# A change to a kernel

A Trainium2 kernel in raw Bass. Each change is traced through the code before it is run; then its result is given, and at the end why.

## The inputs

From the reference program:

~~~python
D_MODEL = 1024
BATCH = 1
SEQ = 256
DEPTH = 1
ATTN_HEADS = 8
HEAD_DIM = D_MODEL // 16
ATTN_WIDTH = ATTN_HEADS * HEAD_DIM
ROPE_DIM = HEAD_DIM // 4
ROPE_THETA = 500000.0
MOBA_BLOCK = 256
MOBA_TOP_K = 3
QUERY_CHUNK = 64
POOL_WINDOWS = (2, 4, 8, 16)
POOL_GROUPS = len(POOL_WINDOWS)
POOL_WIDTH = D_MODEL // 2
POOL_GROUP_DIM = POOL_WIDTH // POOL_GROUPS
N_BRANCHES = 2
IN_WIDTH = 3 * ATTN_WIDTH + POOL_WIDTH + N_BRANCHES * D_MODEL
D_FF = 2816
CONV_WIDTH = 3
EPS = 1e-6
NEG_INF = -1e30
MIX_WIDTH = D_MODEL
CONV_CH = MIX_WIDTH // 2
RWKV_CH = MIX_WIDTH - CONV_CH
RWKV_HEAD = 64
RWKV_HEADS = RWKV_CH // RWKV_HEAD
CONV_WIDTH_2 = 31
LORA_W = 64
LORA_A = 64
LORA_G = 128
RWKV_PROJ = 3 * RWKV_CH + LORA_W + LORA_A + LORA_G
IN_PROJ = 2 * CONV_CH + RWKV_PROJ
RWKV_SPLITS = [RWKV_CH, 2 * RWKV_CH, 3 * RWKV_CH, 3 * RWKV_CH + LORA_W, 3 * RWKV_CH + LORA_W + LORA_A]
PEER_HEADS = 8
PEER_NKEYS = 128
PEER_EXPERTS = PEER_NKEYS * PEER_NKEYS
PEER_DQ = 256
def setup_inputs(seed=0):
    out = dict(first_inputs(seed))
    for name, value in second_inputs(seed + 1).items():
        if name != "x":
            out[name + "_2"] = value
    return out
def setup_inputs(seed=0):
    import zlib
    import numpy as np
    out = dict(_drawn_inputs(seed))
    spreads = {}
    factors = {'norm_mix_g': 4.576,
     'b_gate': 2.944,
     'q_norm_g': 8.0,
     'k_norm_g': 8.0,
     'norm_ffn_g': 3.805,
     'conv_b': 3.99,
     'ada_b_2': 3.942,
     'norm_mix_g_2': 7.234,
     'conv_dw_b_2': 64.0,
     'conv_ln_w_2': 64.0,
     'conv_ln_b_2': 64.0,
     'rwkv_w2_2': 35.688,
     'rwkv_a0_2': 5.326,
     'rwkv_k_k_2': 41.128,
     'rwkv_k_a_2': 5.36,
     'rwkv_gn_w_2': 64.0,
     'rwkv_gn_b_2': 64.0,
     'norm_ffn_g_2': 64.0,
     'final_g_2': 8.066,
     'conv_dw_w_2': 4.813,
     'rwkv_w0_2': 7.643,
     'peer_w_q_2': 8.0,
     'peer_sub_keys_2': 8.0,
     'peer_u_2': 8.0,
     'peer_v_2': 8.0}
    for name, (base, spread) in spreads.items():
        noise = np.random.default_rng([zlib.crc32(name.encode()), seed]).standard_normal(out[name].shape)
        drawn = base * np.exp(spread * noise) if base else spread * noise
        out[name] = __import__('jax').numpy.asarray(drawn.astype(out[name].dtype))
    for name, factor in factors.items():
        out[name] = (out[name] * factor).astype(out[name].dtype)
    return out
~~~

## The kernel

This version passes the check below. Parts that the changes do not touch are left out, as marked.

~~~python
from contextlib import ExitStack
import concourse.bass as bass
from concourse import mybir
F32 = mybir.dt.float32
F32R = mybir.dt.float32r
F16 = mybir.dt.float16
U32 = mybir.dt.uint32
ACT = mybir.ActivationFunctionType
ALU = mybir.AluOpType
AX = mybir.AxisListType.X
P = 128
TOK = 256
D = 1024
KT = D // P
# ... lines 15 to 23 left out
ADA = 6 * D // P
# ... lines 25 to 36 left out
ADA_EARLY, ADA_SLOTS = 16, 8
# ... lines 38 to 88 left out
    for s, step in enumerate(NEUMANN):
# ... lines 90 to 103 left out
class Chain:
    def __init__(self, eng, sem):
        self.eng, self.sem, self.n, self.i, self.per, self.n0 = eng, sem, 0, None, 0, 0
    def mark(self, ins):
        ins.then_inc(self.sem, 1)
        self.n += 1
    def wait(self):
        self.eng.wait_ge(self.sem, self.n if self.i is None else self.i * self.per + self.n)
    def after(self, ins):
        self.mark(ins)
        self.wait()
# ... lines 115 to 120 left out
def build(nc, ins, out):
    with ExitStack() as ctx:
# ... lines 123 to 129 left out
        bank = [ctx.enter_context(nc.psum_tensor(f"bank{b}", [P, 512], F32)) for b in range(8)]
# ... lines 131 to 137 left out
        with nc.sbuf_tensor("xres", [P, KT, TOK], F32) as xres:
# ... lines 139 to 148 left out
        arena = sb("arena", [P, 32768])
        i0T = sb("i0T", [P, TOK])
        def V(name, n=1, at=0):
            return vec[:, COL[name] + at:COL[name] + at + n]
        ident = kept[:, 0:128]
        ones = kept[:, 128:256]
# ... lines 155 to 166 left out
        def column(name, at, each, i):
# ... lines 168 to 171 left out
        A = Arena(NCONST - KEPT)
# ... lines 173 to 191 left out
        rstd = A(TOK)
# ... lines 193 to 223 left out
        B.at = max(B.at, PAST + 7 * 2048)
# ... lines 225 to 227 left out
        B.at = max(B.at, PAST + 9 * 2048)
# ... lines 229 to 243 left out
        HALF = [slice(0, 64), slice(64, 128)]
# ... lines 245 to 262 left out
        sq3, y3, rstd3 = tiles(arena[:, 8192:10240], 8), tiles(arena[:, 10240:12288], 8), arena[:, 12288:12544]
# ... lines 264 to 287 left out
        SPLIT = TOP_FIRST * TOK
        def h_chunk(n, i=0):
            lo = n < TOP_FIRST
            part = arena[:, 0:SPLIT] if lo else arena[:, SPLIT:]
# ... lines 292 to 294 left out
        def h_group(b, i, lo):
            each = (TOP_FIRST if lo else NKEY - TOP_FIRST) * 4
            at = (0 if lo else SPLIT) + b * each
            flat = arena[:, at:at + each] if isinstance(i, int) else arena[:, bass.ds(i * 2 * each + at, each)]
# ... lines 299 to 307 left out
        y_tok = tiles(arena[:, 8192:10240], 2, 1024)
        x_flat = xres[:].rearrange("p a b -> p (a b)")
        spill = ins["spill"]
        S = sem
# ... lines 312 to 316 left out
        def _(sp):
            def load(b, src, n, i=0, per=RING):
                if b >= RING:
                    sp.wait_ge(lo_ready, b - RING + 1 + per * i)
# ... lines 321 to 324 left out
                sp.dma_start(raw[:, b % RING], src).then_inc(landed[b % RING], 16)
            def load_all(b, src, n0, count):
                assert count % RING == 0
                with sp.Fori(0, count // RING) as i:
                    for p in range(RING):
                        load(b + p, src, 4 * i + (n0 + p), i)
            def ada_load(n):
                place, s, _ = ada_place(n)
                if ADA_RING <= n < ADA_EARLY:
                    sp.wait_ge(S("ada_used"), n - ADA_RING + 1)
                if n == ADA_EARLY:
                    sp.wait_ge(S("branch_lo"), 4)
                if n >= ADA_EARLY + ADA_SLOTS:
                    sp.wait_ge(S("ada_used"), n - ADA_SLOTS + 1)
                sp.dma_start(place, ins["ada"][n]).then_inc(ada_landed[s], 16)
            sp.dma_start(x_flat, xT).then_inc(S("x_landed"), 16)
            for b in range(W_OUT):
# ... lines 342 to 344 left out
                if 22 <= b < 22 + ADA_EARLY - ADA_RING:
                    ada_load(b - 22 + ADA_RING)
            for k in range(KT):
                load(W_OUT + k, ins["w_out"], k)
                if k >= 4:
                    ada_load(ADA_EARLY + k - 4)
# ... lines 351 to 356 left out
            for h in range(2):
                load(FFN + h, up, h)
                ada_load(ADA_EARLY + 4 + 2 * h)
                ada_load(ADA_EARLY + 5 + 2 * h)
            for q in range(1, NF):
                ffn_loads(q)
                n = ADA_EARLY + 8 + q - 1
                if n < ADA - 8:
                    ada_load(n)
                elif n < ADA - 4:
                    ada_load(ADA - 8 + 2 * (n - ADA + 8))
                    ada_load(ADA - 7 + 2 * (n - ADA + 8))
            load(MIX - 1, down, NF - 1)
            for n in range(22):
                load(MIX + n, ins["w_in2"], n if n < 10 else n + 4 if n < 18 else n - 8)
            for n in range(KT):
                load(W_OUT2 + n, ins["w_out2"], n)
# ... lines 374 to 382 stand in the diff
            def split(b, i=0, per=RING):
                if b >= CHUNKS:
                    return
                s = b % RING
# ... lines 387 to 394 left out
                        split(b + p + AHEAD, i)
            def square(k, dst):
                act.activation(dst[:, k], xres[:, k], ACT.Square).then_inc(S("norm_sq"), 1)
            def load_sqrt():
# ... lines 399 to 405 stand in the diff
                    if shift is None:
                        act.activation(x_hi[:, k], y_[:, k], ACT.Copy).then_inc(S("norm_hi"), 1)
                    else:
                        act.activation(x_hi[:, k], y_[:, k], ACT.Identity, bias=shift[:, k:k + 1])\
# ... lines 410 to 414 left out
            load_sqrt()
            rstd_, y_ = rstd, mixed
# ... lines 417 to 421 left out
            act.dma_start(arena[:, 0:NCONST - KEPT], consts[:, KEPT:NCONST]).then_inc(S("consts_landed"), 16)
            act.dma_start(wpool[:, :, :].rearrange("p a b -> p (a b)"), wpool_d).then_inc(S("table_landed"), 16)
            act.activation(csil[:, :], V("c_2", 8), ACT.Silu).then_inc(S("c_wide"), 1)
            act.wait_ge(S("c_wide"), 1)
            for k in range(KT):
                act.activation(c_wide[:, k], ones[:, 0:32], ACT.Copy, scale=csil[:, k:k + 1]).then_inc(S("c_wide"), 1)
# ... lines 428 to 430 left out
            def exps(h):
# ... lines 432 to 435 left out
                act.activation(pex[:, b, 0:128], sm[:, b, 0:128], ACT.Exp, bias=stats[:, 4 * b:4 * b + 1],
                               accum_out=stats[:, 4 * b + 2:4 * b + 3]).then_inc(S("p_exp"), 1)
                act.activation(pex[:, b, 128:384], sm[:, b, 128:384], ACT.Exp, bias=stats[:, 4 * b + 1:4 * b + 2],
# ... lines 439 to 445 left out
            def pool_taken(half):
                act.wait_ge(S("pool_mixed"), half + 1)
                for g in (2 * half, 2 * half + 1):
                    act.activation(pool_out[:, g], bank[6][:, (g % 2) * TOK:(g % 2) * TOK + TOK], ACT.Copy,
                                   scale=V("pool_scale", 1, g)).then_inc(S("pool_out"), 1)
            for j in range(32):
# ... lines 452 to 460 left out
                else:
                    m = act.activation(gates[:, j - 16], src, ACT.Identity, bias=V("b_gate", 1, j - 16))
# ... lines 463 to 466 left out
                if j == 8:
                    act.wait_ge(S("qk_ssq"), 1)
                    act.activation(qk_rstd, bank[2][:, 0:32], ACT.Sqrt, bias=V("eps"), scale=1.0 / 64).then_inc(S("qk_std"), 1)
# ... lines 470 to 506 left out
            load_sqrt()
            for k in range(KT):
                split(W_OUT + k + AHEAD)
                act.wait_ge(S("x_added"), k + 1)
# ... lines 511 to 513 left out
            def ffn_step(q, i=0):
                b = FFN + 3 * q - 1 if q else FFN
                for h in range(2):
# ... lines 517 to 522 left out
                    act.activation(cv[:, h], bank[h][:, 0:TOK], ACT.Identity, scale=column("conv_w", (2 * q + h) * 3 + 2, 24, i),
                                   bias=column("conv_b", 2 * q + h, 8, i)).then_inc(S("up_taken"), 1)
# ... lines 525 to 539 left out
            for k in range(KT):
                act.wait_ge(S("x_added"), KT + k // 2 + 1)
                square(k, sq3)
            rstd_, y_ = rstd3, y3
# ... lines 544 to 564 left out
            for f in range(4):
                half = slice((f % 2) * TOK, (f % 2) * TOK + TOK)
                act.activation(sw[:, f], bank[2 + f // 2][:, half], ACT.Sigmoid, bias=V("rwkv_w0_2", 1, f)).then_inc(S("decay"), 1)
            for f in range(4):
                half = slice((f % 2) * TOK, (f % 2) * TOK + TOK)
                act.activation(aa[:, f], bank[4 + f // 2][:, half], ACT.Sigmoid, bias=V("rwkv_a0_2", 1, f)).then_inc(S("rate"), 1)
# ... lines 571 to 579 left out
            act.activation(kk_rstd, bank[2][:, 0:16], ACT.Sqrt).then_inc(S("kk_norm"), 1)
# ... lines 581 to 584 left out
            act.activation(e2[:, :, :], cum[:, :, :], ACT.Exp, scale=LAMBDA).then_inc(S("e2"), 1)
            gate_part(13)
            act.wait_ge(S("cum"), 5)
            act.activation(sw[:, :, :], sw[:, :, :], ACT.Exp, scale=-LAMBDA).then_inc(S("e3"), 1)
# ... lines 589 to 596 left out
            def tap_pair(m):
# ... lines 598 to 600 left out
                for f in (2 * g, 2 * g + 1):
                    ins_ = act.activation(tap_product[:, 2 * (m % 3) + f % 2], cy[:, f, tap:tap + 256], ACT.Copy,
                                          scale=V("conv_dw_w_2", 1, 31 * f + tap))
# ... lines 604 to 638 left out
            act.activation(rstd2, bank[6][:, 0:TOK], ACT.Sqrt, bias=V("eps", 1, 2), scale=1.0 / 512).then_inc(S("ln_std"), 1)
# ... lines 640 to 643 left out
            for f in range(4):
                act.wait_ge(S("ln_y"), f + 1)
                act.activation(co[:, f], co[:, f], ACT.Silu, scale=V("conv_ln_w_2", 1, f), bias=V("conv_ln_b_2", 1, f))\
# ... lines 647 to 653 left out
            act.activation(y_rstd, bank[4][:, 0:16], ACT.Sqrt, bias=V("eps", 1, 1), scale=1.0 / 64).then_inc(S("y_std"), 1)
# ... lines 655 to 657 left out
            load_sqrt()
            for k in range(KT):
                split(W_OUT2 + k + AHEAD)
                act.wait_ge(S("x_added"), KT + 4 + k + 1)
# ... lines 662 to 687 left out
            def gates_in(g):
                act.wait_ge(S("hots_lo"), g + 1)
                for k in range(4):
                    m = act.activation(hot[:, g % 2, 0, k], hot[:, g % 2, 0, k], ACT.Copy, scale=gT[:, 4 * g + k:4 * g + k + 1])
# ... lines 692 to 737 left out
            for half in range(2):
                if half == 0:
                    act.wait_ge(S("bank_done"), 9)
# ... lines 741 to 751 stand in the diff
            own = Chain(dve, S("dve_step"))
            def split(b, i=0, per=RING):
                if b >= CHUNKS:
# ... lines 755 to 765 left out
            def sum_squares(n, s_):
                dve.wait_ge(S("norm_sq"), KT * (n + 1))
                for w in (4, 2, 1):
                    own.after(dve.tensor_tensor(s_[:, 0:w], s_[:, 0:w], s_[:, w:2 * w], ALU.add))
# ... lines 770 to 779 stand in the diff
                        continue
                    dve.wait_ge(S("norm_hi"), KT * n + k + 1)
                    if shift is None:
                        dve.tensor_tensor(x_lo[:, k], y_[:, k], x_hi[:, k].bitcast(F32), ALU.subtract)\
                           .then_inc(S("norm_lo"), 1)
                    else:
                        dve.scalar_tensor_tensor(x_lo[:, k], y_[:, k], shift[:, k:k + 1], x_hi[:, k].bitcast(F32),
                                                 ALU.add, ALU.subtract).then_inc(S("norm_lo"), 1)
            dve.memset(upool[:, :, 0:16], 0.0).then_inc(S("pads_zero"), 1)
            rstd_, y_ = rstd, mixed
            sum_squares(0, sq)
            split(0)
            norm(0, V("norm_mix_g", 8))
# ... lines 793 to 796 left out
            def normed(f):
                dve.wait_ge(S("qk_spread"), f + 1)
                for h, t in enumerate((f, 4 + f)):
                    m = dve.scalar_tensor_tensor(rs[:, t], qkv[:, t], V(("q_norm_g", "k_norm_g")[h]), bank[2 + f][:, h * TOK:h * TOK + TOK],
                                                 ALU.mult, ALU.mult)
                m.then_inc(S("qk_normed"), 1)
            def rotated(f):
                v = [x.rearrange("p (c f) t -> p f c t", c=2)[:, f] for x in (rt, rs, qkv[:, 0:8])]
                dve.wait_ge(S("qk_turned"), f + 1)
                own.mark(dve.tensor_tensor(v[0], bank[2 + f][:, :].rearrange("p (a t) -> p a t", a=2),
                                           sinb.broadcast_to([P, 2, TOK]), ALU.mult))
                own.after(dve.tensor_tensor(v[2], v[1], cosb.broadcast_to([P, 2, TOK]), ALU.mult))
                dve.tensor_tensor(v[2], v[2], v[0], ALU.add).then_inc(S("qk_rotated"), 1)
            def scores(h):
# ... lines 811 to 815 left out
                own.mark(dve.tensor_reduce(stats[:, 4 * b:4 * b + 1], sm[:, b, 0:128], AX, ALU.max))
# ... lines 817 to 819 left out
            def rows(h):
                b = h % 2
                dve.wait_ge(S("p_exp"), 2 * h + 2)
                own.after(dve.reciprocal(stats[:, 8 + 2 * b:10 + 2 * b], stats[:, 4 * b + 2:4 * b + 4]))
                own.mark(dve.tensor_scalar(pex[:, b, 0:128], pex[:, b, 0:128], stats[:, 8 + 2 * b:9 + 2 * b], None, ALU.mult))
# ... lines 825 to 843 left out
            def modulation_cols(g):
                dve.wait_ge(S("ada_turned"), g + 1)
                dve.tensor_tensor(mod[:, 8 * g:8 * g + 8], ada_bank(g)[:, 0:8], V("ada_b_2", 8, 8 * g), ALU.add)\
                   .then_inc(S("ada_read"), 1)
            dve.wait_ge(S("kept_landed"), 16)
            for e in range(2):
                own.mark(dve.tensor_tensor(pick[:, e:e + 1], ident[:, 32 * e:32 * e + 1], ident[:, 64 + 32 * e:65 + 32 * e], ALU.add))
            own.wait()
            dve.sem_inc(S("picks"), 1)
            for j in range(32):
# ... lines 854 to 859 left out
                if j == 9:
                    dve.wait_ge(S("qk_std"), 1)
                    dve.reciprocal(qk_rstd, qk_rstd).then_inc(S("qk_std"), 1)
# ... lines 863 to 896 left out
            own.wait()
            dve.sem_inc(S("mixed"), 1)
# ... lines 899 to 917 left out
            for k in range(KT):
                split(W_OUT + k + AHEAD)
                dve.wait_ge(chunk_used, W_OUT + k + 1)
                dve.tensor_tensor(xres[:, k], bank[k % 4][:, 0:TOK], xres[:, k], ALU.add).then_inc(S("x_added"), 1)
            dve.memset(upad[:, :, 0:2], 0.0).then_inc(S("pads_zero"), 1)
            dve.wait_ge(S("x_added"), KT)
            norm(1, V("norm_ffn_g", 8))
            def ffn_step(q, i=0):
                b = FFN + 3 * q - 1 if q else FFN
                for h in range(2):
# ... lines 928 to 932 left out
                    own.wait()
# ... lines 934 to 952 left out
            for n in range(4):
# ... lines 954 to 958 left out
                dve.tensor_tensor(xres[:, v], bank[4 + n][:, :].rearrange("p (a t) -> p a t", a=2), xres[:, v], ALU.add)\
                   .then_inc(S("x_added"), 1)
# ... lines 961 to 965 left out
            rstd_, y_ = rstd3, y3
# ... lines 967 to 969 left out
            dve.tensor_scalar(keep_mu, V("rwkv_mu_2", 14), -1.0, 1.0, ALU.mult, ALU.add).then_inc(S("pads_zero"), 1)
# ... lines 971 to 986 left out
            for f in range(4):
                dve.tensor_scalar(kk[:, f], xk[:, f], V("rwkv_k_k_2", 1, f), None, ALU.mult).then_inc(S("kk"), 1)
# ... lines 989 to 1003 left out
            own.wait()
# ... lines 1005 to 1008 left out
            dve.reciprocal(kk_rstd, kk_rstd).then_inc(S("kk_norm"), 1)
# ... lines 1010 to 1014 left out
            own.wait()
# ... lines 1016 to 1019 left out
            own.wait()
            dve.sem_inc(S("mixer_made"), 1)
# ... lines 1022 to 1030 left out
            dve.sem_inc(S("mixer_made"), 1)
            dve.wait_ge(S("gated"), 5)
            for n in range(4):
                dve.wait_ge(chunk_used, MIX + 14 + n + 1)
                own.after(dve.tensor_tensor(cy[:, n, 30:286], bank[n % 2][:, 0:TOK], sgb[:, n], ALU.mult))
                dve.sem_inc(S("conv_in"), 1)
# ... lines 1037 to 1047 left out
            own.wait()
            dve.sem_inc(S("mixer_made"), 1)
# ... lines 1050 to 1064 left out
            for n, (kind, dst) in enumerate(GRAM):
                for b in range(4):
# ... lines 1067 to 1071 left out
                    own.wait()
                    dve.sem_inc(S("gram_masked"), 1)
# ... lines 1074 to 1102 left out
            own.wait()
            dve.sem_inc(S("mixer_made"), 1)
# ... lines 1105 to 1127 left out
            own.wait()
# ... lines 1129 to 1134 left out
            for t in range(2):
                dve.wait_ge(S("sa_prod"), t + 1)
                for e in range(2):
                    half = (x.rearrange("p (f e i) -> p e f i", f=4, e=2)[:, e] for x in (sa[:, t], m2[:, t]))
# ... lines 1139 to 1154 left out
            dve.reciprocal(y_rstd, y_rstd).then_inc(S("y_std"), 1)
            own.wait()
# ... lines 1157 to 1168 left out
            for k in range(KT):
                split(W_OUT2 + k + AHEAD)
                dve.wait_ge(chunk_used, W_OUT2 + k + 1)
                dve.scalar_tensor_tensor(xres[:, k], bank[k % 4][:, 0:TOK], mod[:, 16 + k:17 + k], xres[:, k], ALU.mult, ALU.add)\
                   .then_inc(S("x_added"), 1)
            dve.wait_ge(S("x_added"), 2 * KT + 4)
# ... lines 1175 to 1195 left out
            dve.sem_inc(S("gate_made"), 1)
# ... lines 1197 to 1203 left out
            def pick_half(c, a, half):
                q = slice(64 * half, 64 * half + 64)
                at = poshl[:, c, a].rearrange("p h k -> p (h k)")[:, q].rearrange("p (q j) -> p q j", j=1).broadcast_to([P, 64, 16])
# ... lines 1207 to 1211 left out
                own.after(dve.tensor_tensor(grid, grid, from_.rearrange("p h (k j) -> p h k j", k=1).broadcast_to([P, 4, 16, 16]), ALU.mult))
# ... lines 1213 to 1215 left out
            pieces = [p for c in range(2) for a in range(2) for half in range(2) for p in (pick_half(c, a, half),)]
# ... lines 1217 to 1225 left out
            own.after(dve.reciprocal(gsum[:, :, :], gsum[:, :, :]))
            own.after(dve.scalar_tensor_tensor(gate[:, :, :, :], gate[:, :, :, :], GATE_SCALE,
                                               gsum.rearrange("p a (h y) -> p a h y", y=1).broadcast_to([P, 2, 8, 16]), ALU.mult, ALU.mult))
            dve.sem_inc(S("gate_made"), 1)
# ... lines 1230 to 1237 left out
            dve.sem_inc(S("gate_made"), 1)
            def hots(g):
                if g >= 2:
                    dve.wait_ge(S("dense"), g - 1)
                e = bank[4][:, :].rearrange("p (c t s) -> p c t s", c=2, s=1)[:, :, 4 * g:4 * g + 4].broadcast_to([P, 2, 4, 128])
                dve.tensor_tensor(hot[:, g % 2], iota.rearrange("p (c k s) -> p c k s", c=1, k=1).broadcast_to([P, 2, 4, 128]), e, ALU.is_equal)\
                   .then_inc(S("hots"), 1)
            def hots_low(g):
                dve.wait_ge(S("hots"), g + 1)
                low = bank[5][:, 4 * g:4 * g + 4].rearrange("p (k s) -> p k s", s=1).broadcast_to([P, 4, 128])
# ... lines 1248 to 1308 left out
            for half in range(2):
                dve.wait_ge(S("bank_done"), 7 + half)
                dve.tensor_copy(y_tok[:, 0, half * 512:half * 512 + 512], bank[4 + half][:, :]).then_inc(S("y_tok0"), 1)
            dve.wait_ge(S("x_moved"), 32)
            for k in range(KT):
                if k % 2 == 0:
# ... lines 1315 to 1327 stand in the diff
            def lo_part(b, i=0):
                pool.wait_ge(hi_ready, b + 1 + RING * i)
                pool.wait_ge(chunk_used, b - RING + 1 + RING * i)
                pool.tensor_tensor(w_lo[:, b % RING], raw[:, b % RING], w_hi[:, b % RING].bitcast(F32), ALU.subtract)\
# ... lines 1332 to 1339 left out
            for g, w in enumerate((pw1, pw2, pw1, pw2)):
                own.mark(pool.tensor_tensor(w[:, g, 16:272], w[:, g, 16:272], ic[:, g], ALU.mult))
            own.wait()
            for g, w in enumerate((pw1, pw2, pw1, pw2)):
                own.mark(pool.tensor_tensor(w[:, g, 16:272], w[:, g, 16:272], upool[:, g, 16:272], ALU.subtract))
            own.wait()
            pool.sem_inc(S("pooled"), 1)
            pool.wait_ge(S("own_taps"), 4)
            for m in range(2 * ACT_TAPS):
# ... lines 1349 to 1353 left out
                if m == 5:
                    eye = C("eye64").rearrange("p (a s) -> p a s", a=1).broadcast_to([P, 4, 64])
# ... lines 1356 to 1362 left out
            first = EXP_U + DENSE_AT + AHEAD + 1
            pool.wait_ge(lo_ready, first)
            with pool.Fori(0, (NKEY - DENSE_AT - 1) // RING) as i:
                for p in range(RING):
# ... lines 1367 to 1372 stand in the diff
                pe.matmul(o, w, xh, start=start, stop=False, skip_group_check=True)
                pe.matmul(o, w, xl, start=False, stop=False, skip_group_check=True)
                return pe.matmul(o, wl, xh, start=False, stop=stop_, skip_group_check=True)
            def keep_busy(b, count):
                for _ in range(count):
                    pe.matmul(bank[b][:, 0:TOK], ident, kept[:, 0:TOK], start=True, stop=True)
# ... lines 1379 to 1395 left out
            def modulation(n0, n1):
                for n in range(n0, n1):
                    place, s, count = ada_place(n)
                    pe.wait_ge(ada_landed[s], count)
                    k, g = n % KT, n // KT
                    if k == 0 and g >= 4:
                        pe.wait_ge(S("ada_read"), g - 1)
                    for e in range(2):
                        r = slice(64 * (k % 2) + 32 * e, 64 * (k % 2) + 32 * e + 32)
                        m = pe.matmul(ada_bank(g)[r, :], c_wide[:, k], place[:, e * 512:e * 512 + 512],
                                      start=k < 2, stop=k >= KT - 2)
                    m.then_inc(S("ada_used"), 1)
            def modulation_sum(g):
# ... lines 1409 to 1411 left out
                for j in range(8):
                    m = pe.matmul(ada_bank(g)[:, j:j + 1], mod_rows[:, j // 4, j % 4 * P:j % 4 * P + P], ones[:, 0:1],
                                  start=j == 0, stop=True, skip_group_check=True)
                m.then_inc(S("ada_turned"), 1)
            def modulation_turn(g):
                pe.wait_ge(S("picks"), 1)
                pe.wait_ge(S("ada_rows"), {2: 1, 5: 2}[g])
                for a in range(4):
                    m = pe.matmul(ada_bank(g)[:, a:a + 5:4], mod_rows[:, g % 2, a * P:a * P + P], pick[:, :], start=a == 0, stop=True,
                                  skip_group_check=True)
# ... lines 1422 to 1433 stand in the diff
                for k in range(KT):
                    pe.wait_ge(S(ready), before + k + 1)
                    c = slice(k * P, k * P + P)
                    m = three(o, w_hi[:, s, c], w_lo[:, s, c], x_hi[:, k], x_lo[:, k], k == 0, k == KT - 1)
                m.then_inc(chunk_used, 1)
# ... lines 1439 to 1445 stand in the diff
                pe.wait_ge(S("qk_rotated"), max(f, b) + 1)
                if h >= 2:
                    pe.wait_ge(S("pT"), h - 1)
                r = slice(p0, p0 + 64)
# ... lines 1450 to 1452 left out
            def turn(h):
                b = h % 2
                pe.wait_ge(S("p_rows"), h + 1)
                for n in range(3):
                    m = pe.transpose(bank[2 + b][:, n * P:n * P + P], pex[:, b, n * P:n * P + P], ident)
# ... lines 1458 to 1469 left out
            def pool_product(half):
# ... lines 1471 to 1473 left out
                if half:
                    pe.wait_ge(S("pool_out"), 2)
                for g in (2 * half, 2 * half + 1):
# ... lines 1477 to 1479 left out
            for j in range(32):
# ... lines 1481 to 1484 left out
                if 5 <= j < 9:
# ... lines 1486 to 1488 left out
                    for n in range(2 * pair, 2 * pair + 2):
                        for t in range(2):
                            m = pe.matmul(bank[2][:, 16 * t + 2 * n:16 * t + 2 * n + 2], sq[:, n, t * P:t * P + P], C("head")[:, 0:65:64],
                                          start=n + t == 0, stop=True, skip_group_check=True)
                    if pair == 3:
                        m.then_inc(S("qk_ssq"), 1)
                if j == 9:
                    pe.wait_ge(S("qk_std"), 2)
                    for f in range(4):
                        for h in range(2):
                            for t in range(2):
                                for e in range(2):
                                    at = 16 * t + 8 * h + 2 * f + e
                                    m = pe.matmul(bank[2 + f][64 * e:64 * e + 64, h * TOK + t * P:h * TOK + t * P + P],
                                                  qk_rstd[:, at:at + 1].broadcast_to([P, 64]), ident, start=True, stop=True)
# ... lines 1504 to 1510 left out
                if j == 12:
                    pe.wait_ge(S("tile_taken"), 12)
                    for t in range(2):
                        for f in range(4):
                            m = pe.transpose(bank[6 + t][:, f * P:f * P + P], qkv[:, 8 + f, t * P:t * P + P], ident)
# ... lines 1516 to 1543 left out
            keep_busy(1, 3)
            reduce_fresh(W_OUT, bank[0][:, 0:TOK], "mixed_lo")
            for k in range(1, KT):
                if k >= 4:
                    pe.wait_ge(S("x_added"), k - 3)
                reduce(W_OUT + k, bank[k % 4][:, 0:TOK])
                if k >= 2:
                    sum_squares(1, k - 2, sq)
            pe.wait_ge(S("x_added"), KT - 1)
            pe.wait_ge(S("c_wide"), KT + 1)
# ... lines 1554 to 1561 stand in the diff
                b = FFN + 3 * q - 1
                for h in range(2):
                    pe.wait_ge(S("up_taken"), 2 * q - 1 + h + 8 * i)
                    reduce(b + h, bank[h][:, 0:TOK], i, 12)
# ... lines 1566 to 1571 left out
                if q in (10, 20):
                    modulation_sum({10: 3, 20: 4}[q])
            pe.wait_ge(S("ffn_lo"), NF)
            spread(MIX - 1, bank[4:8], f_hi[:, :], f_lo[:, :], False, True, signal=True)
# ... lines 1576 to 1583 stand in the diff
                for n in range(n0, n1):
                    if n < 12:
                        pe.wait_ge(S("shifted"), n - 1)
                    elif n < 16:
# ... lines 1588 to 1594 left out
            modulation_turn(ADA // KT - 1)
            mix(3, 7)
            pe.wait_ge(S("lora_in"), 1)
            pe.wait_ge(S("ada_read"), ADA // KT)
# ... lines 1599 to 1611 left out
            def head_sums(o, x):
                for f in range(4):
                    for t in range(2):
                        m = pe.matmul(o[:, 8 * t + 2 * f:8 * t + 2 * f + 2], x[:, f, t * P:t * P + P], C("head")[:, 0:65:64],
                                      start=f + t == 0, stop=True, skip_group_check=True)
                return m
            def head_spread(o, r, f):
                for t in range(2):
                    for e in range(2):
                        at = 8 * t + 2 * f + e
                        m = pe.matmul(o[64 * e:64 * e + 64, (f % 2) * TOK + t * P:(f % 2) * TOK + t * P + P],
                                      r[:, at:at + 1].broadcast_to([P, 64]), ident, start=True, stop=True)
# ... lines 1624 to 1639 left out
            def turn_factor(n, src):
# ... lines 1641 to 1645 left out
                for t in range(2):
                    if n >= 2:
                        pe.wait_ge(S("tok_major"), 2 * n - 3 + t)
                    for f in range(4):
                        m = pe.transpose(bank[(2, 3, 6, 7)[(2 * n + t) % 4]][:, f * P:f * P + P], src[:, f, t * P:t * P + P], ident)
                    m.then_inc(S("turned"), 1)
            for n, src in enumerate((zf, bf, kf, xs[:, 10:14])):
# ... lines 1653 to 1658 left out
            for n, ((l, r), _) in enumerate(GRAM):
                for b in range(4):
# ... lines 1661 to 1668 left out
                    for k in range(4):
                        for c, rc in enumerate(HALF):
                            m = pe.matmul(bank[2 * b + n][rc, k * 64:k * 64 + 64], fm(feat[l], b, k, c), fm(feat[r], b, k, c), start=True, stop=True)
                    m.then_inc(S("gram"), 1)
            for s, step in enumerate(NEUMANN):
# ... lines 1674 to 1710 left out
            for c, rc in enumerate(HALF):
                for t in range(2):
                    for h in range(8):
                        b, k, p0, v = 2 * t + h % 2, h // 2, 64 * (h % 2), slice(h * 64, h * 64 + 64)
                        at = t * TOK + k * 64
                        m = pe.matmul(bank[2 + c][p0:p0 + 64, at:at + 64], zt[rc, t, v], R_[rc, b, k], start=True, stop=True)
# ... lines 1717 to 1725 left out
            for c in range(4):
                t, r = c // 2, slice(64 * (c % 2), 64 * (c % 2) + 64)
                for h in range(8):
                    at = t * TOK + (h // 2) * 64
                    o = bank[2 + c % 2][64 * (h % 2):64 * (h % 2) + 64, at:at + 64]
# ... lines 1731 to 1734 left out
            for f in range(4):
                m = pe.matmul(bank[6][:, 0:TOK], ones, co[:, f], start=f == 0, stop=f == 3)
            m.then_inc(S("ln_mean"), 1)
            pe.wait_ge(S("m2"), 2)
            for c in range(4):
                t, r = c // 2, slice(64 * (c % 2), 64 * (c % 2) + 64)
                for h in range(8):
                    at = t * TOK + (h // 2) * 64
                    o = bank[4 + c % 2][64 * (h % 2):64 * (h % 2) + 64, at:at + 64]
# ... lines 1744 to 1749 left out
            for f in range(4):
                m = pe.matmul(bank[6][:, 0:TOK], ones, cy[:, f, 0:TOK], start=f == 0, stop=f == 3)
            m.then_inc(S("ln_var"), 1)
            for c in range(1, 3):
                keep_busy(7, 2)
# ... lines 1755 to 1759 left out
            keep_busy(7, 2)
# ... lines 1761 to 1772 left out
            for h in range(8):
                for t in range(2):
                    for c, rc in enumerate(HALF):
                        r, f, at = HALF[h % 2], h // 2, t * P + 64 * c
                        m = pe.matmul(y_place(h, t, c), st[r, 2 * t + c, f], rf[r, f, at:at + 64], start=h < 2 and t == 0, stop=False,
                                      skip_group_check=True)
            m.then_inc(S("y_prod"), 1)
            pe.wait_ge(S("y_prod"), 1)
            for h in range(8):
                for t in range(2):
                    pe.wait_ge(S("sa"), 2 * t + 2)
                    b, k, v = 2 * t + h % 2, h // 2, slice(h * 64, h * 64 + 64)
                    for left, right in ((sa, RB), (vt, RK)):
                        for c, rc in enumerate(HALF):
                            m = pe.matmul(y_place(h, t, c), left[rc, t, v], right[rc, b, k], start=False, stop=left is vt, skip_group_check=True)
            m.then_inc(S("y_prod"), 1)
            keep_busy(7, 2)
# ... lines 1790 to 1794 left out
            keep_busy(5, 5)
            pe.wait_ge(S("y_sq"), 1)
            head_sums(bank[4], ysq).then_inc(S("y_var"), 1)
            keep_busy(5, 1)
# ... lines 1799 to 1804 left out
            for k in range(1, KT):
                if k >= 4:
                    pe.wait_ge(S("x_added"), KT + 4 + k - 3)
                reduce(W_OUT2 + k, bank[k % 4][:, 0:TOK])
                if k >= 2:
# ... lines 1810 to 1816 stand in the diff
                if h == 0:
                    pe.wait_ge(S("table_landed"), 48)
                if h >= 4:
                    pe.wait_ge(S("scores"), h - 3)
# ... lines 1821 to 1840 left out
            for n in range(NKEY):
# ... lines 1842 to 1850 left out
                if n == TURN_AT:
                    pe.wait_ge(S("gate_made"), GATE_DONE_AT)
                    pe.wait_ge(S("scores"), 8)
                    for c in range(2):
                        for a in range(2):
                            pe.transpose(bank[4][:, c * TOK + a * P:c * TOK + a * P + P], isel[:, c, a].rearrange("p h k -> p (h k)"), ident)
                    for a in range(2):
                        m = pe.transpose(bank[5][:, a * P:a * P + P], gate[:, a].rearrange("p h k -> p (h k)"), ident)
# ... lines 1859 to 1861 left out
            def v_step(n, i=0, first=False, last=False):
# ... lines 1863 to 1865 left out
                for a in range(2):
# ... lines 1867 to 1869 left out
                    order = [(half, *part) for half in range(2) for part in parts] if last else [(half, *part) for part in parts for half in range(2)]
                    for at, (half, left, right, begins, ends) in enumerate(order):
                        m = pe.matmul(bank[4 + 2 * a + half][:, :], left, right[:, s, half * 512:half * 512 + 512],
                                      start=begins, stop=ends, skip_group_check=True)
                        if last and at % 3 == 2 and (a, half) != (1, 1):
# ... lines 1875 to 1884 left out
            for k in range(KT):
                pe.wait_ge(S("y_tok0"), k // 4 + 1)
                pe.wait_ge(S("y_tok1"), k // 4 + 1)
                for a in range(2):
                    m = pe.transpose(bank[k // 2][:, (k % 2) * TOK + a * P:(k % 2) * TOK + a * P + P], y_tok[:, a, k * P:k * P + P], ident)
                if k % 2:
# ... lines 1891 to 1898 stand in the diff
    p, f = q[:, None], q[None, :]
    c = {"ident": p == f, "ones": np.ones((P, P)), "iota": np.broadcast_to(f, (P, P)), "head": p // 64 == f // 64}
    rot = np.zeros((P, P))
    for h in range(2):
# ... lines 1903 to 1916 left out
    cos, sin = np.ones((64, TOK)), np.zeros((64, TOK))
# ... lines 1918 to 1920 left out
    c["inv_count"] = np.broadcast_to(np.concatenate([1 / np.minimum(t + 1, w) for w in (2, 4, 8, 16)])[None], (P, 4 * TOK))
    c["reset"] = np.broadcast_to((t % 64 != 0)[None], (P, TOK))
# ... lines 1923 to 1925 left out
def kernel(**inputs):
# ... lines 1927 to 1939 left out
    vectors = {
# ... lines 1941 to 1943 left out
        "eps": np.broadcast_to(np.array([[1e-6, 64e-5, 1e-5]], np.float32), (P, 3)),
    }
    lora = np.concatenate([np.concatenate([g["rwkv_w2_2"][0], g["rwkv_a2_2"][0]], 0), g["rwkv_g2_2"][0]], 1)
    arrays = {
# ... lines 1948 to 1958 left out
        "ada": g["ada_w_2"][0].reshape(KT, P, 6, CHUNK).transpose(2, 0, 1, 3).reshape(ADA, P, CHUNK),
# ... lines 1960 to 1963 left out
        "v": g["peer_v_2"].reshape(NKEY, NKEY, D).transpose(1, 0, 2),
# ... lines 1965 to 1973 left out
    return got.reshape(P, KT, TOK).transpose(2, 1, 0).reshape(1, TOK, D)
~~~

## The check

Each version is built for the chip and then run in the instruction-level simulator with its race detector on. The run must end, and the outputs must be finite and agree with the reference within bounds. A version can fail by a data race, a semaphore race, a deadlock, NaN or inf, wrong values, a read of memory that it has not written, or a refusal by the build. The simulator fills memory that was never written with NaN and refuses most reads of bytes that still belong to an earlier tile. The race detector takes semaphore waits and drains, with what follows from them, as order. Queue order serves between TensorE's matmuls and transposes, except in the row-tile case below; on another engine it does not order a compute instruction's write after an earlier compute instruction's read, whatever the distance. It also counts as data races, when nothing orders them, two engines on one PSUM bank and 32-partition quadrant, reads included; two matmuls from different row tiles of one tiling mode into one bank and quadrant; and two Pool instructions in which different Q7 cores both read or both write the same 16 partitions, the cores being counted from each operand's start partition. A wait on an engine's compute instruction covers its earlier compute instructions. Most reads of SBUF or PSUM bytes last written under another tensor's name are refused, padding included.

## Change 1, to the kernel above

~~~diff
--- before.py
+++ after.py
@@ -374,9 +374,10 @@
             load_all(W_Q, ins["w_q"], 0, 16)
             load_all(EXP_U, ins["u"], 0, NKEY)
             load_all(EXP_V, ins["v"], 0, NKEY)
-            sp.wait_ge(S("out_ready"), 1)
-            sp.dma_start(out, arena[:, 0:2048]).then_inc(S("out_stored"), 16)
-            sp.wait_ge(S("out_stored"), 16)
+            for n, half in enumerate((1, 0)):
+                sp.wait_ge(S("out_ready"), n + 1)
+                sp.dma_start(out[:, 1024 * half:1024 * half + 1024], arena[:, 1024 * half:1024 * half + 1024]).then_inc(S("out_stored"), 16)
+            sp.wait_ge(S("out_stored"), 32)
         @block.scalar
         def _(act):
             own = Chain(act, S("act_step"))
@@ -399,7 +400,7 @@
                 act.activation(warm[:, :], V("eps"), ACT.Sqrt)
             def norm(n, shift=None):
                 act.wait_ge(S("norm_ssq"), n + 1)
-                act.activation(rstd_[:, :], bank[7][:, 0:TOK], ACT.Sqrt, bias=V("eps"), scale=1.0 / D)\
+                act.activation(rstd_[:, 0:2], bank[7][:, 0:2], ACT.Sqrt, bias=V("eps"), scale=1.0 / D)\
                    .then_inc(S("norm_std"), 1)
                 for k in range(KT):
                     act.wait_ge(S("norm_y"), KT * n + k + 1)
@@ -741,11 +742,12 @@
                 else:
                     act.wait_ge(chunk_used, CHUNKS)
                 act.activation(y_tok[:, 1, half * 512:half * 512 + 512], bank[6 + half][:, :], ACT.Copy).then_inc(S("y_tok1"), 1)
+            load_sqrt()
             for k in range(KT):
                 act.wait_ge(S("x_added"), 2 * KT + 4 + k + 1)
                 act.activation(arena[:, 2048 + k * TOK:2304 + k * TOK], xres[:, k], ACT.Square).then_inc(S("norm_sq"), 1)
             act.wait_ge(S("norm_ssq"), 5)
-            act.activation(arena[:, 4096:4096 + TOK], bank[4][:, 0:TOK], ACT.Sqrt, bias=V("eps"), scale=1.0 / D)\
+            act.activation(arena[:, 4096:4098], bank[4][:, 0:2], ACT.Sqrt, bias=V("eps"), scale=1.0 / D)\
                .then_inc(S("norm_std"), 1)
         @block.vector
         def _(dve):
@@ -770,10 +772,11 @@
                 dve.sem_inc(S("norm_sum"), 1)
             def norm(n, g, shift=None):
                 dve.wait_ge(S("norm_std"), n + 1)
-                own.after(dve.reciprocal(rstd_, rstd_))
+                dve.reciprocal(rstd_[:, 0:2], rstd_[:, 0:2]).then_inc(S("norm_column"), 1)
+                dve.wait_ge(S("norm_spread"), n + 1)
                 for step in range(KT + 2):
                     if step < KT:
-                        dve.scalar_tensor_tensor(y_[:, step], xres[:, step], g[:, step:step + 1], rstd_, ALU.mult, ALU.mult)\
+                        dve.scalar_tensor_tensor(y_[:, step], xres[:, step], g[:, step:step + 1], bank[7][:, TOK:2 * TOK], ALU.mult, ALU.mult)\
                            .then_inc(S("norm_y"), 1)
                     k = step - 2
                     if k < 0:
@@ -1315,13 +1318,17 @@
                     dve.wait_ge(S("y_turned"), k // 2 + 1)
                 dve.scalar_tensor_tensor(xres[:, k], bank[k // 2][:, (k % 2) * TOK:(k % 2) * TOK + TOK], mod[:, 40 + k:41 + k],
                                          xres[:, k], ALU.mult, ALU.add).then_inc(S("x_added"), 1)
+            for k in range(4, KT):
+                own.mark(dve.tensor_scalar(arena[:, k * TOK:k * TOK + TOK], xres[:, k], V("final_g_2", 1, k), None, ALU.mult))
+            own.wait()
             dve.wait_ge(S("norm_std"), 5)
-            fr = arena[:, 4096:4096 + TOK]
-            own.after(dve.reciprocal(fr, fr))
-            for k in range(KT):
-                own.mark(dve.scalar_tensor_tensor(arena[:, k * TOK:k * TOK + TOK], xres[:, k], V("final_g_2", 1, k), fr, ALU.mult, ALU.mult))
-            own.wait()
-            dve.sem_inc(S("out_ready"), 1)
+            dve.reciprocal(arena[:, 4096:4098], arena[:, 4096:4098]).then_inc(S("norm_column"), 1)
+            dve.wait_ge(S("norm_spread"), 4 + 1)
+            dve.wait_ge(S("final_gain"), 4)
+            factor = bank[4][:, TOK:2 * TOK].rearrange("p (a t) -> p a t", a=1).broadcast_to([P, 4, TOK])
+            for half in (1, 0):
+                o = arena[:, 1024 * half:1024 * half + 1024].rearrange("p (k t) -> p k t", k=4)
+                dve.tensor_tensor(o, o, factor, ALU.mult).then_inc(S("out_ready"), 1)
         @block.gpsimd
         def _(pool):
             own = Chain(pool, S("pool_step"))
@@ -1367,6 +1374,10 @@
                     lo_part(first + p, i)
             for b in range(first + (NKEY - DENSE_AT - 1) // RING * RING, EXP_V + AHEAD):
                 lo_part(b)
+            for k in range(4):
+                pool.wait_ge(S("x_added"), 2 * KT + 4 + k + 1)
+                pool.tensor_scalar(arena[:, k * TOK:k * TOK + TOK], xres[:, k], V("final_g_2", 1, k), None, ALU.mult)\
+                    .then_inc(S("final_gain"), 1)
         @block.tensor
         def _(pe):
             def three(o, w, wl, xh, xl, start, stop_):
@@ -1422,12 +1433,21 @@
                 m.then_inc(S("ada_turned"), 1)
             def sum_squares(n, k, s_):
                 pe.wait_ge(S("norm_sq"), KT * n + k + 1)
-                m = pe.matmul(bank[7][:, 0:TOK], ones, s_[:, k], start=k == 0, stop=k == KT - 1, skip_group_check=True)
+                for t in range(2):
+                    m = pe.matmul(bank[7][:, t:t + 1], s_[:, k, t * P:t * P + P], ones[:, 0:1], start=k + t == 0, stop=k == KT - 1,
+                                  skip_group_check=True)
                 if k == KT - 1:
                     m.then_inc(S("norm_ssq"), 1)
             def sum_summed(n, s_):
                 pe.wait_ge(S("norm_sum"), n)
-                pe.matmul(bank[7][:, 0:TOK], ones, s_[:, 0], start=True, stop=True).then_inc(S("norm_ssq"), 1)
+                for t in range(2):
+                    m = pe.matmul(bank[7][:, t:t + 1], s_[:, 0, t * P:t * P + P], ones[:, 0:1], start=t == 0, stop=True, skip_group_check=True)
+                m.then_inc(S("norm_ssq"), 1)
+            def norm_spread(n, column, b=7):
+                pe.wait_ge(S("norm_column"), n + 1)
+                for t in range(2):
+                    m = pe.matmul(bank[b][:, TOK + t * P:TOK + t * P + P], column[:, t:t + 1].broadcast_to([P, P]), ident, start=True, stop=True)
+                m.then_inc(S("norm_spread"), 1)
             def reduce_fresh(b, o, ready, before=0):
                 s = b % RING
                 pe.wait_ge(lo_ready, b + 1)
@@ -1439,7 +1459,9 @@
             pe.wait_ge(S("kept_landed"), 16)
             keep_busy(6, 5)
             sum_summed(1, sq)
-            keep_busy(6, 6)
+            keep_busy(6, 2)
+            norm_spread(0, rstd)
+            keep_busy(6, 3)
             reduce_fresh(0, bank[0][:, 0:TOK], "norm_lo")
             def score(h):
                 f, p0, b = h // 2, 64 * (h % 2), h % 2
@@ -1554,8 +1576,9 @@
             modulation(ADA_EARLY, ADA_EARLY + 2)
             sum_squares(1, KT - 2, sq)
             sum_squares(1, KT - 1, sq)
-            modulation(ADA_EARLY + 2, ADA_EARLY + 8)
-            keep_busy(4, 3)
+            modulation(ADA_EARLY + 2, ADA_EARLY + 3)
+            norm_spread(1, rstd)
+            modulation(ADA_EARLY + 3, ADA_EARLY + 8)
             reduce_fresh(FFN, bank[0][:, 0:TOK], "norm_lo", KT)
             reduce(FFN + 1, bank[1][:, 0:TOK])
             def ffn_step(q, i=0):
@@ -1576,8 +1599,10 @@
             modulation(ADA - 8, ADA - 3)
             keep_busy(1, 3)
             sum_summed(2, sq3)
-            modulation(ADA - 3, ADA)
-            keep_busy(1, 5)
+            modulation(ADA - 3, ADA - 2)
+            norm_spread(2, rstd3)
+            modulation(ADA - 2, ADA)
+            keep_busy(1, 3)
             reduce_fresh(MIX, bank[0][:, 0:TOK], "norm_lo", 2 * KT)
             reduce(MIX + 1, bank[1][:, 0:TOK])
             def mix(n0, n1):
@@ -1810,7 +1835,9 @@
                     sum_squares(3, k - 2, sq3)
             sum_squares(3, KT - 2, sq3)
             sum_squares(3, KT - 1, sq3)
-            keep_busy(5, 8)
+            keep_busy(5, 2)
+            norm_spread(3, rstd3)
+            keep_busy(5, 3)
             reduce_fresh(W_Q, bank[0][:, 0:TOK], "norm_lo", 3 * KT)
             def score(h):
                 pe.wait_ge(S("q_taken"), 2 * h + 2)
@@ -1891,8 +1918,11 @@
                     m.then_inc(S("y_turned"), 1)
             for k in range(KT):
                 pe.wait_ge(S("norm_sq"), 4 * KT + k + 1)
-                m = pe.matmul(bank[4][:, 0:TOK], ones, arena[:, 2048 + k * TOK:2304 + k * TOK], start=k == 0, stop=k == KT - 1)
+                for t in range(2):
+                    at = 2048 + k * TOK + t * P
+                    m = pe.matmul(bank[4][:, t:t + 1], arena[:, at:at + P], ones[:, 0:1], start=k + t == 0, stop=k == KT - 1, skip_group_check=True)
             m.then_inc(S("norm_ssq"), 1)
+            norm_spread(4, arena[:, 4096:4098], 4)
 def constants():
     import numpy as np
     q = np.arange(P)
~~~

### Trace

**Step 1: the hunks in order.**
- SP: the single output store becomes two, half 1 then half 0. They wait on `out_ready` 1 and 2, and `out_stored` is awaited at 32.
- ACT `norm`: Sqrt shrinks to `bank[7][:, 0:2]` -> `rstd_[:, 0:2]`.
- ACT end: `load_sqrt()` is added, and the final Sqrt becomes `bank[4][:, 0:2]` -> `arena[:, 4096:4098]`.
- DVE `norm`: reciprocal of two columns increments `norm_column`, a wait on `norm_spread` follows, and y takes its factor from `bank[7][:, 256:512]`.
- DVE end: gains for k=4..7 go into arena 1024:2048 before the `norm_std` wait. Then come the reciprocal and two `tensor_tensor` by `bank[4][:, 256:512]`.
- Pool end: gains for k=0..3 go into arena 0:1024 and increment `final_gain`.
- PE: `sum_squares` and `sum_summed` produce two columns, the new `norm_spread` transposes and spreads them, and it is placed at norms 0..3 and at the end on bank 4. `keep_busy` counts change.

**Step 2: the column arithmetic.** `pe.matmul(bank[7][:, t:t + 1], s_[:, k, t * P:t * P + P], ones[:, 0:1], ...)` gives out[m] = the sum over p of s[p, 128t+m], so tokens lie on partitions. In `norm_spread`, the lhsT is the column broadcast to [P, P] and the rhs is `ident`, so out[any, n] = column[n] at 256+128t+n. Both halves come out in token order. The values agree with the old row form.

**Step 3: the accumulate flags.** In `sum_squares`, start is true only at k=0, t=0. That clears the bits of the whole bank on the four quadrants, as the Trainium skill states under PSUM. Column 1 at k=0 then finds clear bits and overwrites, and k=1..7 add in both columns. In `norm_spread` both matmuls have start=True; the second clears the first's bits but not its data, and nothing accumulates there afterwards. The columns 0:2 were already read by ACT, because `norm_column` follows `norm_std`.

**Step 4: does DVE's longer reading of bank 7 meet a PE write?** DVE now reads bank 7 through eight y steps.
- Norm 0: PE runs `keep_busy(6, 3)`, then `reduce_fresh` into bank 0, which waits for `norm_lo` up to 8. The last `norm_lo` is later on DVE than all y steps, so later bank 7 writes are ordered.
- Norm 1: PE runs `modulation(ADA_EARLY + 3, ADA_EARLY + 8)`, g=2. The definition of `ada_bank` is left out. In the passing code the same group runs between the bank 7 sums and beside ACT's Sqrt of bank 7, which would have spoiled the sums if it were bank 7.
- Norm 2: entries 46 and 47 (ADA = 48), g=5, ran beside the same Sqrt before.
- Norm 3: `keep_busy(5, 3)` into bank 5, then `reduce_fresh` into bank 0.
No conflict appears in printed lines.

**Step 5: deadlock at the new wait.** DVE's `norm_spread` wait needs PE to get past entry 18 at norm 1. SP issues `ada_load(18)` after `load(W_OUT + 6)`, which needs only earlier chunks' splits. At norm 2, PE must get past entry 45, which SP loads in the FFN loop at n=42 and which needs `ada_used` 38. Neither needs anything DVE does after its wait. No cycle.

**Step 6: rstd reuse.** The PE read of `rstd` in `norm_spread(0)` precedes the matmul whose `norm_ssq` releases ACT's next Sqrt write, and that wait covers earlier PE work. `own.after` on the reciprocal is gone, but the path `norm_column` -> PE -> `norm_spread` brings the same order back to DVE. The y instruction has one PSUM tensor input, bank 7, so it is legal.

**Step 7: the final PE and ACT side.** PE's first write to bank 4 follows its `y_tok0` waits, so DVE's copy out of bank 4 is done. The ACT squares fill arena 2048:4096 behind `x_added` 2·8+4+k+1. `load_sqrt()` rewrites `warm`, which no printed line reads.

**Step 8: the final Pool side.** Pool waits `x_added` 21..24 for k=0..3, then reads `xres[:, k]` and writes arena 0:1024. DVE waits `final_gain` 4 before using it. SP's first store waits for `out_ready` 1, which comes after half 1 is written; the second waits for 2. DVE's half order (1, 0) matches SP's.

**Step 9: the final DVE gains. Who orders their read of `xres`?** The writes: for k=0..7, `dve.scalar_tensor_tensor(xres[:, k], ..., xres[:, k], ALU.mult, ALU.add).then_inc(S("x_added"), 1)`. Directly after the loop comes `own.mark(dve.tensor_scalar(arena[:, k * TOK:k * TOK + TOK], xres[:, k], ...))` for k=4..7. Run by hand, the DVE queue is: wait `y_turned` 3, write 4, write 5, wait `y_turned` 4, write 6, write 7, read 4, read 5, read 6, read 7. Each read is four instructions behind its write.

Could a wait between them carry the order? `y_turned` 4 comes from PE transposes, whose waits are `y_tok0` and `y_tok1`; none depends on writes 4 or 5. Nothing at all is awaited between write 7 and read 7. `own.wait()` stands after the reads, and `norm_std` 5 is awaited later still. Before the change all eight reads stood behind `dve.wait_ge(S("norm_std"), 5)`, which through ACT's `x_added` waits covered every write. The move took that cover away.

**Step 10: does queue order on DVE serve?** The Trainium skill says the drain after a Vector op does not make a same-engine read-after-write safe, though it also measured that one intervening DVE op removed the stale read. Here three intervene, so silicon values would probably be right. The check, however, counts semaphore waits and drains as order and grants queue order to TensorE alone. The kernel is written in that spirit: `dve.wait_ge(S("x_added"), KT)` before norm 1 and `dve.wait_ge(S("x_added"), 2 * KT + 4)` after the W_OUT2 loop wait for DVE's own increments. The Pool loops over `pw1, pw2` put `own.wait()` between writes and reads that lie four instructions apart.

**Step 11: weighing.** The numbers, banks and counts of the spread scheme hold on the printed lines. The one open access is DVE's read of `xres[:, 4:8]` after its own writes with no wait, on every schedule. The remaining doubt is whether the detector accepts a read that far behind the write on one engine. The forecast is a data race on `xres`.

Verdict before the run: it fails with a data race (chance of passing: 35 in 100).

### Result

The version failed with a data race.

~~~text
RaceCondition: Single-core race (core 0)
READ(xres) without proper synchronization with prior op WRITE(xres) which is DVE instruction #1687, but this READ is only synchronized with DVE instructions through #1682.
Prior Instruction I-6626 : DVE TensorScalarPtr wait:S[y_turned]>=3 out=[dt.float32@xres_set+1024:[[2048, 128], [1, 256]]] in=[dt.float32@bank2_set:[[512, 128], [1, 256]], dt.float32@mod_set+44:[[48, 128], [1, 1]], dt.float32@xres_set+1024:[[2048, 128], [1, 256]]] op0=AluOpType.mult reverse0=False op1=AluOpType.add reverse1=False apply_transpose=False is_tensor_scalar_addr=False is_scalar_tensor_tensor=True is_tensor_tensor_scan=False negate_second_output=False  update:S[x_added]++1
Current Instruction I-6631 : DVE TensorScalarPtr out=[dt.float32@arena_set+1024:[[32768, 128], [1, 256]]] in=[dt.float32@xres_set+1024:[[2048, 128], [1, 256]], dt.float32@vec_set+468:[[475, 128], [1, 1]]] op0=AluOpType.mult reverse0=False op1=AluOpType.bypass reverse1=False apply_transpose=False is_tensor_scalar_addr=False is_scalar_tensor_tensor=False is_tensor_tensor_scan=False negate_second_output=False  update:S[dve_step]++1
~~~

## Trying a fix

Step 9 found this fault. READ(xres) at `xres_set+1024`, updating `dve_step`, is the k=4 gain I-6631; WRITE(xres), DVE #1687, is I-6626, the k=4 addition behind `y_turned` 3. Its order reaches only #1682. A repair needs DVE's own wait for `x_added` 28 before the loop.

~~~diff
--- before.py
+++ after.py
@@ -1319,4 +1319,5 @@
                 dve.scalar_tensor_tensor(xres[:, k], bank[k // 2][:, (k % 2) * TOK:(k % 2) * TOK + TOK], mod[:, 40 + k:41 + k],
                                          xres[:, k], ALU.mult, ALU.add).then_inc(S("x_added"), 1)
+            dve.wait_ge(S("x_added"), 3 * KT + 4)
             for k in range(4, KT):
                 own.mark(dve.tensor_scalar(arena[:, k * TOK:k * TOK + TOK], xres[:, k], V("final_g_2", 1, k), None, ALU.mult))
~~~

The printed loops add 8, 4, 8 and 8 to `x_added`, so 28 is exactly the final total and covers all four reads. Every increment precedes the wait in the DVE queue, so no deadlock arises. Pool's gain reads already wait for 21 to 24, and `own.wait()` and `final_gain` cover the last products. The remaining risk is a later fault hidden by this one, in the final column, bank 4 or stores; the printed waits appear to close each. Chance of passing: 88 in 100.

The patched version passed the check.

The run confirms that the order after `xres` writes was the missing part; the patched version was not run on a chip. The patch cures the fault. "A repair needs DVE's own wait for `x_added` 28" is too strong: the k=4 read needs only 25, and 28 is needed at k=7. No run tested the change's hunks alone.

## Why change 1 failed

The deciding rule comes from the check's text and the message: DVE queue order is not order, and a semaphore wait is. In the passing kernel these reads stood behind `norm_std` 5, which ACT raises after its waits for all eight final `x_added` increments.

The Trainium skill, under VectorE, says the DRAIN does not make a same-engine read-after-write safe, but also reports that one intervening DVE op removed the stale read. Three stand between each write and its read here, so harm on a chip is unsettled.

The trace in hindsight. Step 9 decided it and holds. Step 4 rested in part on the left-out `ada_bank`. The doubt left in step 11, whether three intervening DVE instructions satisfy the detector, is settled: they do not. The patched version, which differs by one wait, shows that the rest of the change, taken together, passes in the simulator, including the `norm_spread` scheme, its accumulate flags and the new waits.

To carry over. When a change moves a read on an engine other than TensorE ahead of a wait, check whether that wait was also what ordered the read after the same engine's own earlier writes; if so, a semaphore wait that covers those writes, or a drain, must stand before the read, since instructions in between do not count as order for the detector.
